# A change to a kernel

A Trainium2 kernel in Tile for eight cores. Each change is traced through the code before it is run; then its result is given, and at the end why.

## The inputs

From the reference program:

~~~python
D_MODEL = 1024
BATCH = 1
SEQ = 256
DEPTH = 2
N_MIXERS = 2
ATT_HEADS = 16
ATT_HEAD_DIM = D_MODEL // ATT_HEADS
MOBA_BLOCK = 256
MOBA_TOPK = 3
MOBA_Q_CHUNK = 64
RET_HEADS = 4
RET_KEY_DIM = D_MODEL // RET_HEADS
RET_VAL_DIM = 2 * RET_KEY_DIM
RET_CHUNK = 128
FFN_DIM = 2816
CONV_WIDTH = 3
LN_EPS = 1e-5
GN_EPS = 1e-5
DEEPNORM_ALPHA = (2.0 * DEPTH) ** 0.25
DEEPNORM_BETA = (8.0 * DEPTH) ** -0.25
N_ATT_LAYERS = (DEPTH + 1) // 2
N_RET_LAYERS = DEPTH // 2
NEG_INF = -1e30
kernel_name = "moba_retnet_interleaved_deepnorm_convffn"
_drawn_inputs = setup_float32
def setup_float32(seed: int = 0) -> dict:
    key = jax.random.key(0)
    ks = jax.random.split(key, 16)
    f32 = jnp.float32
    D, F = D_MODEL, FFN_DIM
    ret_in = 2 * RET_HEADS * RET_KEY_DIM + 2 * RET_HEADS * RET_VAL_DIM
    ret_v = RET_HEADS * RET_VAL_DIM
    def nrm(k, shape, fan_in, scale=1.0):
        return jax.random.normal(k, shape, f32) * (fan_in ** -0.5) * scale
    return {
        "x": jax.random.normal(ks[0], (BATCH, SEQ, D), f32),
        "att_w_in": nrm(ks[1], (N_ATT_LAYERS, D, 3 * D), D),
        "att_w_out": nrm(ks[2], (N_ATT_LAYERS, D, D), D, DEEPNORM_BETA),
        "ret_w_in": nrm(ks[3], (N_RET_LAYERS, D, ret_in), D),
        "ret_w_out": nrm(ks[4], (N_RET_LAYERS, ret_v, D), ret_v, DEEPNORM_BETA),
        "ret_gn_g": 1.0 + 0.02 * jax.random.normal(ks[5], (N_RET_LAYERS, ret_v), f32),
        "ret_gn_b": 0.02 * jax.random.normal(ks[6], (N_RET_LAYERS, ret_v), f32),
        "mix_ln_g": 1.0 + 0.02 * jax.random.normal(ks[7], (DEPTH, D), f32),
        "mix_ln_b": 0.02 * jax.random.normal(ks[8], (DEPTH, D), f32),
        "ffn_ln_g": 1.0 + 0.02 * jax.random.normal(ks[9], (DEPTH, D), f32),
        "ffn_ln_b": 0.02 * jax.random.normal(ks[10], (DEPTH, D), f32),
        "ffn_w_up": nrm(ks[11], (DEPTH, D, 2 * F), D),
        "ffn_conv_w": nrm(ks[12], (DEPTH, CONV_WIDTH, 2 * F), CONV_WIDTH),
        "ffn_conv_b": 0.02 * jax.random.normal(ks[13], (DEPTH, 2 * F), f32),
        "ffn_w_down": nrm(ks[14], (DEPTH, F, D), F, DEEPNORM_BETA),
    }
def setup_float32(seed=0):
    import zlib
    import numpy as np
    out = dict(_drawn_inputs(seed))
    spreads = {}
    factors = {'ret_gn_g': 8.0, 'ret_gn_b': 8.0, 'ffn_conv_b': 5.871}
    for name, (base, spread) in spreads.items():
        noise = np.random.default_rng([zlib.crc32(name.encode()), seed]).standard_normal(out[name].shape)
        drawn = base * np.exp(spread * noise) if base else spread * noise
        out[name] = __import__('jax').numpy.asarray(drawn.astype(out[name].dtype))
    for name, factor in factors.items():
        out[name] = (out[name] * factor).astype(out[name].dtype)
    return out
def setup_inputs():
    return {k: jnp.asarray(v).astype(jnp.bfloat16) for k, v in setup_float32(0).items()}
~~~

## The kernel

This version passes the check below. Parts that the changes do not touch are left out, as marked.

~~~python
import ml_dtypes
import numpy as np
from concourse import mybir
import concourse.bass as bass
from concourse.masks import make_identity
A = mybir.AluOpType
AF = mybir.ActivationFunctionType
AX = mybir.AxisListType
BF = mybir.dt.bfloat16
F32 = mybir.dt.float32
ALPHA = 4.0 ** 0.25
# ... lines 12 to 18 stand in the diff
    t = np.zeros((8, 128, 272), np.float32)
    for c in range(8):
        h = c // 2
        t[c, :, c] = 1.0
        t[c, :, 8 + 2 * h : 10 + 2 * h] = 1.0
# ... lines 24 to 38 left out
def kernel(tc, ins, outs):
    nc = tc.nc
    out = outs[0]
    V, S, G, T = nc.vector, nc.scalar, nc.gpsimd, nc.tensor
# ... lines 43 to 45 left out
    with (
        tc.sbuf_pool(name="cst", bufs=1) as P,
        tc.sbuf_pool(name="tmp", bufs=1) as W,
        tc.psum_pool(name="pmm", bufs=1) as PM,
        tc.psum_pool(name="psm", bufs=1) as PS,
    ):
        xn = P.tile([128, 2, 1024], BF, name="xn")
        xo = P.tile([128, 2, 128], BF, name="xo")
# ... lines 54 to 60 stand in the diff
        kb = P.tile([128, 2, 256], BF, name="kb")
        tri = P.tile([128, 128], BF, name="tri")
        one3 = P.tile([128, 1], BF, name="one3")
        oner = P.tile([128, 128], BF, name="oner")
        rows = P.tile([128, 128], BF, name="rows")
        gbrow = P.tile([128, 1024], BF, name="gbrow")
        idb = P.tile([128, 128], BF, name="idb")
        idf = P.tile([128, 128], F32, name="idf")
        exps = P.tile([128, 2], F32, name="exps")
        vT = P.tile([128, 128], BF, name="vT")
        vTf = P.tile([128, 128], F32, name="vTf")
# ... lines 72 to 75 left out
        def follow(ins_, dep):
            tc.add_manual_dep(
                ins_.ins, dep.ins.name,
# ... lines 79 to 81 left out
        def D(out, in_):
# ... lines 83 to 85 left out
            bulk.append(ins_)
            return ins_
        make_identity(nc, idb[:])
        G.memset(tri[:], 0.0)
        G.affine_select(out=tri[:], in_=tri[:], compare_op=A.is_ge, fill=-1e30, base=0, pattern=[[-1, 128]], channel_multiplier=1)
        x2 = ins["x"][0].rearrange("(h p) d -> h p d", p=128)
        wi = ins["att_w_in"][0].rearrange("(k p) (s c) -> s p k c", p=128, s=3)
# ... lines 93 to 110 left out
        for nm in ("mix_ln_g", "mix_ln_b", "ffn_ln_g", "ffn_ln_b"):
            D2(out=rows[r : r + 16, :], in_=ins[nm].rearrange("l (k c) -> (l k) c", c=128))
# ... lines 113 to 126 left out
        for nm in ("ret_gn_g", "ret_gn_b"):
            nc.sync.dma_start(out=rows[r : r + 2, :], in_=ins[nm][0, bass.ds(pid * 256, 256)].rearrange("(t c) -> t c", c=128))
# ... lines 129 to 140 left out
        D(out=xo[:], in_=ins["x"][0].rearrange("(h p) d -> p h d", p=128)[:, :, bass.ds(pid * 128, 128)])
        wo = ins["att_w_out"][0].rearrange("(k p) c -> p k c", p=128)
# ... lines 143 to 149 left out
            V.memset(cn[:, j, 1:2], -1.0 / n)
        def load_ffn(i):
            wu = ins["ffn_w_up"][i].rearrange("(k p) f -> p k f", p=128)
            ls = []
            for s in range(2):
# ... lines 155 to 163 stand in the diff
        late = load_ffn(0)
        for s, off in enumerate((hd * 256, hd * 256 + 1024, pid * 256 + 4096, pid * 256 + 2048)):
            for kh in range(2):
                late.append((w_ret[:, kh * 4 : kh * 4 + 4, s, :], wr[:, kh * 4 : kh * 4 + 4, bass.ds(off, 256)]))
        late.append((cst[:, 16:272], ct[:, 16:272]))
        wro = ins["ret_w_out"][0].rearrange("(k p) c -> p k c", p=128)
        for kh in range(4):
            late.append((w_ro[:, kh * 4 : kh * 4 + 4, :], wro[:, kh * 4 : kh * 4 + 4, bass.ds(pid * 128, 128)]))
        late += load_ffn(1)
        shared = []
        def rbuf(shape, dt, nm):
            t = P.tile(shape, dt, name=nm)
            shared.append(t)
            return t
# ... lines 178 to 187 stand in the diff
                sm = cc.sems[next(semi)]
                n = cc.remote_dma_broadcast_einops(dst, src, remote_sem=sm, repeat=pat)
                cc.wait_inc(sm, n, acquire=[dst])
            def a2a(dst, src):
# ... lines 192 to 194 left out
            own = P.tile([128, 8], F32, name="own")
            acol = P.tile([128, 3, 4], F32, name="acol")
            hcol = P.tile([128, 4], F32, name="hcol")
            xT = P.tile([128, 2, 8, 128], BF, name="xT")
            xr = P.tile([128, 2, 128], F32, name="xr")
            xrg = P.tile([128, 2, 128], F32, name="xrg")
# ... lines 201 to 204 left out
            rq = P.tile([128, 2, 256], BF, name="rq")
            rk = P.tile([128, 2, 256], BF, name="rk")
            rv = P.tile([128, 2, 256], BF, name="rv")
            pair = cst[:, 8:16].unsqueeze(2).to_broadcast([128, 8, 3])
# ... lines 209 to 215 stand in the diff
                def reg(fn):
                    assert name not in STEPS, name
                    STEPS[name] = fn
                    return fn
                return reg
            sv = {}
# ... lines 222 to 228 stand in the diff
                warm(f"S.w{j}", n, tag)
            def later(j):
                @step(f"S.l{j}")
                def _():
                    D(*late[j])
            for j in range(len(late)):
                later(j)
            @step("S.mz")
            def _():
                V.memset(qz[:], 0.0)
                V.memset(vz[:], 0.0)
            @step("S.mw")
            def _():
                V.memset(gbrow[:], 0.0)
            @step("S.dw")
            def _():
                for u, sfx in enumerate(("_g", "_b")):
                    nc.sync.dma_start(out=gbrow[u : u + 1, :], in_=ins["ffn_ln" + sfx][1:2, :])
            @step("S.mg")
            def _():
                V.memset(gbp[:], 0.0)
            @step("S.ms")
# ... lines 251 to 255 left out
            @step("S.ms0")
            def _():
                V.memset(sr_up[0][:], 0.0)
            @step("S.ms1")
            def _():
                V.memset(sr_up[1][:], 0.0)
            @step("S.ms2")
            def _():
                V.memset(sr_ret[:], 0.0)
            @step("S.ms3")
            def _():
                V.memset(rbt[:, 2:8, :], 0.0)
                V.memset(us[1][:, :, 0:2], 0.0)
            @step("S.ms4")
            def _():
                V.memset(w_up[1][:, :, :, 352:384], 0.0)
            @step("S.idf")
            def _():
                V.tensor_copy(idf[:], idb[:])
            @step("S.xo")
            def _():
                sv["xo"] = PS.tile([128, 2, 128], BF, name="pxo", tag="sB")
# ... lines 278 to 280 left out
            def _():
                V.tensor_scalar(xr[:], sv["xo"][:], ALPHA, None, op0=A.mult)
            @step("S.pv")
            def _():
                sv["pv"] = PS.tile([128, 128], BF, name="pv", tag="sB")
                T.transpose(sv["pv"][:], rows[:], idb[:])
            @step("S.pve")
            def _():
                V.tensor_copy(vT[:], sv["pv"][:])
                V.tensor_copy(vTf[:], sv["pv"][:])
# ... lines 291 to 305 left out
            def _():
                V.tensor_scalar(xrg[:], xr[:], col(OWN["mix_ln_g", 0]), None, op0=A.mult)
            chain = [("mix_ln", 0), ("ffn_ln", 0), ("mix_ln", 1), ("ffn_ln", 1)]
            def cols_of(j):
                @step(f"S.col{j}")
                def _():
                    nm, l = chain[j]
                    nm2, l2 = chain[j + 1]
# ... lines 314 to 319 left out
            def _():
                for j, nm in enumerate(("ret_gn_g", "ret_gn_b")):
                    V.tensor_scalar(hcol[:, 2 * j : 2 * j + 2], vTf[:, OWN[nm] : OWN[nm] + 2], 0.5, None, op0=A.mult)
# ... lines 323 to 340 left out
            def v_rows(kh):
                @step("S.rv" + "ab"[kh])
                def _():
                    if kh == 0:
                        sv["psr"] = PM.tile([128, 256], F32, name="psr", tag="mA1")
# ... lines 346 to 350 left out
            def _():
                S.activation(sr_ret[:, 6:8, :], sv["psr"][:], AF.Copy)
            def half(h):
                X = "AB"[h]
                TS = "s" + X
                hs = slice(h * 128, h * 128 + 128)
                B = {}
                def tmp(shape, dt, nm):
                    return W.tile(shape, dt, name=nm, tag=nm + X)
                def mmt(shape, dt, nm, slot):
                    return PM.tile(shape, dt, name=nm, tag=f"m{X}{slot}")
                ZN = 130 if h == 0 else 128
                def col_steps(pre, s, src, dst):
# ... lines 364 to 366 left out
                    def _():
                        B["cx", s] = tmp([128, 3, 2], BF, f"cx{s}")
                        V.tensor_copy(B["cx", s][:], src()[:, :, 128:130])
                    @step(f"{pre}ct{s}")
                    def _():
                        if s == 0:
                            B["sT"] = mmt([128, 2, 3, 128], BF, "sT", 2)
                        for j in range(3):
                            T.transpose(B["sT"][0:2, s, j, :], B["cx", s][:, j, :], idb[:])
                    @step(f"{pre}ce{s}")
                    def _():
                        S.activation(dst, B["sT"][0:2, s, :, :], AF.Copy)
                def smt(shape, dt, nm):
                    return PS.tile(shape, dt, name=nm, tag=TS)
                def stat_steps(pre, src, n, j, dst, masked):
                    @step(pre + "ps")
                    def _():
                        zt, sq = src()
                        B["pst"] = pst = smt([128, 3], F32, "pst")
                        for d in range(n):
                            T.matmul(pst[:, 0:1], sq[:, d, :], cn[:, j, 0:1], start=(d == 0), stop=(d == n - 1))
                        for d in range(n):
                            T.matmul(pst[:, 1:3], zt[:, d, :], cn[:, j, 0:2], start=(d == 0), stop=(d == n - 1))
                    @step(pre + "st")
                    def _():
                        if masked:
                            B["st"] = tmp([128, 8, 3], F32, "stm")
                            V.tensor_tensor(B["st"][:], B["pst"][:].unsqueeze(1).to_broadcast([128, 8, 3]), pair, op=A.mult)
                        else:
                            B["st"] = tmp([128, 3], F32, "st")
                            sv[pre + "st"] = V.tensor_copy(B["st"][:], B["pst"][:])
                    @step(pre + "sx")
                    def _():
                        (a2a if masked else gather)(dst[:], B["st"][:])
                def recv_steps(pre, recv, ri, rows_too=True):
                    @step(pre + "sr")
                    def _():
                        B["rr"] = rr = W.tile([128, 5], F32, name="rr", tag=f"rr{X}", bufs=2)
                        V.tensor_reduce(rr[:, 0:3], recv[:].rearrange("p r c -> p c r"), axis=AX.X, op=A.add)
                        B["ve"] = ve = tmp([128, 1], F32, "ve")
                        V.scalar_tensor_tensor(ve[:], rr[:, 1:2], rr[:, 2:3], rr[:, 0:1], op0=A.mult, op1=A.add)
                        V.tensor_scalar(ve[:], ve[:], EPS, EPS, op0=A.add, op1=A.max)
                    if not rows_too:
                        @step(pre + "pw")
                        def _():
                            G.tensor_tensor(B["rr"][:, 4:5], B["ve"][:], exps[:, 0:1], op=A.pow)
                        @step(pre + "bm")
                        def _():
                            B["pb"] = smt([128, 2, 128], F32, "pb")
                            T.matmul(B["pb"][:, 0, :], B["rr"][:, 2:3].to_broadcast([128, 128]), idf[:], start=True, stop=True)
                        @step(pre + "bme")
                        def _():
                            B["nm"] = tmp([128, 128], F32, "nmu")[:]
                            S.activation(B["nm"], B["pb"][:, 0, :], AF.Copy)
                        @step(pre + "br")
                        def _():
                            T.matmul(B["pb"][:, 1, :], B["rr"][:, 4:5].to_broadcast([128, 128]), idf[:], start=True, stop=True)
                        @step(pre + "bre")
                        def _():
                            B["rs"] = tmp([128, 128], F32, "rstd")[:]
                            S.activation(B["rs"], B["pb"][:, 1, :], AF.Copy)
                        return
                    @step(pre + "rm")
                    def _():
                        B["r3"] = tmp([128, 3], BF, "r3")
                        V.tensor_copy(B["r3"][:, 0:1], B["rr"][:, 2:3])
                    @step(pre + "pw")
                    def _():
                        G.tensor_tensor(B["r3"][:, 2:3], B["ve"][:], exps[:, 0:1], op=A.pow)
                    @step(pre + "sd")
                    def _():
                        V.tensor_tensor(B["r3"][:, 1:2], B["ve"][:], B["r3"][:, 2:3], op=A.mult)
                    @step(pre + "br")
                    def _():
                        B["pb"] = smt([128, 3, 128], F32, "pb")
                        T.matmul(B["pb"][0:3, 2, :], B["r3"][:], idb[:], start=True, stop=True)
                    @step(pre + "rw")
                    def _():
                        B["rb"] = rbt[:, ri, :]
                        S.activation(rbt[0:3, ri, :], B["pb"][0:3, 2, :], AF.Copy)
                    @step(pre + "bc")
                    def _():
                        for u, r in ((0, 2), (1, 0)):
                            T.matmul(B["pb"][:, u, :], idb[:, r : r + 1].to_broadcast([128, 128]), rbt[:, ri, :], start=True, stop=True)
                    @step(pre + "bre")
                    def _():
                        B["bc"] = W.tile([128, 2, 128], F32, name="bc", tag="bc" + X)
                        S.activation(B["bc"][:], B["pb"][:, 0:2, :], AF.Copy)
                        B["rs"] = B["bc"][:, 0, :]
                        B["nm"] = B["bc"][:, 1, :]
                def res_steps(pre, j):
                    @step(pre + "ra")
                    def _():
                        B["ra"] = tmp([128, 128], F32, "ra")
                        RA.tensor_tensor(B["ra"][:], B["z"][:, 0, :], B["nm"], op=A.add)
                    @step(pre + "rb")
                    def _():
                        RA.tensor_tensor(B["ra"][:], B["ra"][:], B["rs"], op=A.mult)
                    @step(pre + "ro")
                    def _():
                        B["ro"] = tmp([128, 2, 128], F32, "ro")
                        for u in (1, 0):
                            S.activation(B["ro"][:, u, :], B["ra"][:], AF.Identity, bias=acol[:, j, 2 * u + 1 : 2 * u + 2], scale=acol[:, j, 2 * u : 2 * u + 1])
                def z_steps(pre, i, res, gcol):
                    @step(pre + "zg")
                    def _():
                        B["zg"] = tmp([128, 128], BF, "zg")
                        sv[pre + "zg"] = V.scalar_tensor_tensor(B["zg"][:], B["py"][:], gcol, res()[1], op0=A.mult, op1=A.add)
                    @step(pre + "zx")
                    def _():
                        gather(R_z[i][h][:, :, 0:128], B["zg"][:])
                    @step(pre + "z")
                    def _():
                        B["z"] = tmp([128, 1, 128], F32, "z")
                        V.tensor_tensor(B["z"][:, 0, :], B["py"][:], res()[0], op=A.add)
# ... lines 482 to 509 left out
                def _():
                    for i in range(2):
                        V.tensor_scalar(qz[i * 64 : i * 64 + 64, i, hs], B["pq"][i * 64 : i * 64 + 64, :], 0.125, None, op0=A.mult)
# ... lines 513 to 518 left out
                def _():
                    S.activation(kT[:, hs], B["pk"][:], AF.Copy)
# ... lines 521 to 526 left out
                def _():
                    for i in range(2):
                        S.activation(vz[:, h, i, i * 64 : i * 64 + 64], B["pv"][:, i * 64 : i * 64 + 64], AF.Copy)
# ... lines 530 to 538 left out
                def _():
                    for i in range(2):
                        T.matmul(B["ps"][:, i, 0:nk], qz[:, i, hs], kT[:, 0:nk], start=False, stop=(i == 1), skip_group_check=True)
                @step(p0 + "mx")
                def _():
                    B["nmx"] = tmp([128, 2], F32, "nmx")
                    V.tensor_reduce(B["nmx"][:], B["ps"][:, :, 0:nk], axis=AX.X, op=A.max, negate=True)
# ... lines 546 to 553 left out
                    def _():
                        S.activation(dum[:], B["su"][:, 0:1], AF.Gelu)
# ... lines 556 to 561 left out
                        V.tensor_scalar(B["pn"][:, i, 0:nk], B["pe"][:, i, 0:nk], rs[:, i : i + 1], None, op0=A.mult)
# ... lines 563 to 569 left out
                def _():
                    B["pT"] = tmp([128, 2, 2, 128], BF, "pT")
                    V.tensor_copy(B["pT"][:, :, 0 : h + 1, :], B["ptp"][:, :, 0 : h + 1, :])
# ... lines 573 to 581 left out
                def _():
                    B["ao"] = tmp([128, 128], BF, "ao")
                    sv[X + ".a.oe"] = S.activation(B["ao"][:], B["po"][:], AF.Copy)
                @step(p0 + "ox")
                def _():
                    gather(R_o[h][:], B["ao"][:])
                @step(p0 + "y")
                def _():
                    B["py"] = smt([128, 128], F32, "py")
                    for k in range(8):
                        T.matmul(B["py"][:], w_o[:, k, :], R_o[h][:, k, :], start=(k == 0), stop=(k == 7))
                z_steps(p0, 0, lambda: (xr[:, h, :], xrg[:, h, :]), col(OWN["mix_ln_g", 0]))
                def ffn(l, zi, zo, gcol):
                    p0 = f"{X}.f{l}."
                    sr, u, zr = sr_up[l], us[l], R_z[zi][h]
                    def up(s, j):
                        def go():
                            if j == 0:
                                B["pu", s] = mmt([128, 3, ZN], F32, "pu", s)
                            for k in range(8):
                                T.matmul(B["pu", s][:, j, :], w_up[l][:, k, s, j * 128 : j * 128 + 128], zr[:, k, :],
# ... lines 603 to 605 left out
                    for s in range(2):
                        for j in range(3):
                            up(s, j)
                        col_steps(p0, s, lambda s=s: B["pu", s], sr[0:2, s, :])
                    def corr(s):
                        @step(f"{p0}k{s}")
                        def _():
                            for j in range(3):
                                T.matmul(B["pu", s][:, j, 0:128], sr[:, s, j * 128 : j * 128 + 128], B["rb"],
                                         start=False, stop=(j == 2), skip_group_check=True)
                        @step(f"{p0}ue{s}")
                        def _():
                            V.tensor_tensor(u[:, s * 3 : s * 3 + 3, 2 + h * 128 : 130 + h * 128], B["pu", s][:, :, 0:128],
                                            B["rs"].unsqueeze(1).to_broadcast([128, 3, 128]), op=A.mult)
                        @step(f"{p0}c{s}")
                        def _():
                            B["pc", s] = p = mmt([128, 3, 128], F32, "pc", 2 - 2 * s)
                            for t in range(3):
                                for w in range(3):
                                    T.matmul(p[:, t, :], dgi(l, s, t, w),
# ... lines 626 to 672 stand in the diff
                    p0 = f"{X}.r."
                    zr = R_z[1][h]
                    recv_steps(p0, R_s[1][h], 2 + h)
                    def proj(b, j):
                        def go():
                            if j == 0:
                                B["rp", b] = mmt([128, 3, ZN], F32, "prp", b)
                            m = b * 3 + j
                            for k in range(8):
                                T.matmul(B["rp", b][:, j, :], w_ret[:, k, m // 2, (m % 2) * 128 : (m % 2) * 128 + 128], zr[:, k, :],
                                         start=(j == 0 and k == 0), stop=False, skip_group_check=True)
                        step(f"{p0}p{b}{j}")(go)
                    for b in range(2):
                        for j in range(3):
                            proj(b, j)
                        col_steps(p0, b, lambda b=b: B["rp", b], sr_ret[0:2, b * 3 : b * 3 + 3, :])
                    def pcorr(b):
                        @step(f"{p0}k{b}")
                        def _():
                            for j in range(3):
                                T.matmul(B["rp", b][:, j, 0:128], sr_ret[:, b * 3 + j, :], B["rb"],
# ... lines 694 to 697 left out
                    def _():
                        B["rpv"] = mmt([128, 256], F32, "prv", 2)
                        for k in range(8):
                            T.matmul(B["rpv"][:], zr[:, k, 0:128], w_ret[:, k, 3, :], start=(k == 0), stop=False)
                    @step(p0 + "rc")
                    def _():
                        B["rc"] = tmp([128, 1], F32, "rc")
                        V.tensor_copy(B["rc"][:], B["r3"][:, 2:3])
                    @step(p0 + "kv")
                    def _():
                        T.matmul(B["rpv"][:], B["rb"], sr_ret[:, 6:8, :], start=False, stop=True)
                    def rstd2():
                        return B["rs"].unsqueeze(1).to_broadcast([128, 2, 128])
                    @step(p0 + "qe")
                    def _():
                        V.tensor_tensor(rq[:, :, hs], B["rp", 0][:, 0:2, 0:128], rstd2(), op=A.mult)
                    @step(p0 + "ke")
                    def _():
                        V.tensor_tensor(rk[:, 0, hs], B["rp", 0][:, 2, 0:128], B["rs"], op=A.mult)
                        V.tensor_tensor(rk[:, 1, hs], B["rp", 1][:, 0, 0:128], B["rs"], op=A.mult)
                    @step(p0 + "ve")
                    def _():
                        S.activation(rv[:, h, :], B["rpv"][:], AF.Copy, scale=B["rc"][:])
                    @step(p0 + "gge")
                    def _():
                        B["gg"] = tmp([128, 2, 128], F32, "gg")
                        V.tensor_tensor(B["gg"][:], B["rp", 1][:, 1:3, 0:128], rstd2(), op=A.mult)
# ... lines 725 to 745 left out
                    def _():
                        B["rof"] = tmp([128, 2, 128], BF, "rof")
                        S.activation(B["rof"][:], B["rpo"][:], AF.Copy)
                    @step(p0 + "oq")
                    def _():
                        B["rsq"] = tmp([128, 2, 128], BF, "rsq")
                        S.activation(B["rsq"][:], B["rpo"][:], AF.Square)
# ... lines 753 to 755 left out
                    def _():
                        B["th"] = tmp([128, 2, 128], F32, "th")
                        S.activation(B["th"][:], B["gg"][:], AF.Tanh, scale=0.5)
                    @step(p0 + "sg")
                    def _():
                        V.scalar_tensor_tensor(B["gg"][:], B["th"][:], 1.0, B["gg"][:], op0=A.add, op1=A.mult)
# ... lines 762 to 770 left out
                        V.tensor_tensor(B["om"][:], B["rof"][:], B["nm"].unsqueeze(1).to_broadcast([128, 2, 128]), op=A.add)
                        for t in range(2):
                            V.scalar_tensor_tensor(B["om"][:, t, :], B["gg"][:, t, :], hcol[:, t : t + 1], B["om"][:, t, :], op0=A.mult, op1=A.mult)
# ... lines 774 to 776 left out
                            V.tensor_tensor(B["om"][:, t, :], B["om"][:, t, :], B["rs"], op=A.mult)
# ... lines 778 to 780 left out
                        def _():
                            gather(R_r[h][t][:], B["og", t][:])
# ... lines 783 to 790 left out
                    z_steps(p0, 2, lambda: (B["ro"][:, 0, :], B["ro"][:, 1, :]), col(OWN["mix_ln_g", 1]))
# ... lines 792 to 794 left out
                def tr(b):
                    @step(f"{p0}t{b}")
                    def _():
                        B["pf", b] = mmt([128, 512], F32, "pf", 1 + b)
                        for k in range(4):
                            T.matmul(B["pf", b][:, k * 128 : k * 128 + 128], R_z[3][h][:, b * 4 + k, :], idb[:], start=(k == 0), stop=False, skip_group_check=True)
                tr(0)
                tr(1)
                @step(p0 + "sr")
                def _():
                    B["rr"] = rr = W.tile([128, 5], F32, name="rr", tag=f"rr{X}", bufs=2)
                    V.tensor_reduce(rr[:, 0:3], R_s[3][h][:].rearrange("p r c -> p c r"), axis=AX.X, op=A.add)
                    B["ve"] = ve = tmp([128, 1], F32, "ve")
                    V.scalar_tensor_tensor(ve[:], rr[:, 1:2], rr[:, 2:3], rr[:, 0:1], op0=A.mult, op1=A.add)
                    V.tensor_scalar(ve[:], ve[:], EPS, EPS, op0=A.add, op1=A.max)
                @step(p0 + "pw")
                def _():
                    G.tensor_tensor(B["rr"][:, 4:5], B["ve"][:], exps[:, 0:1], op=A.pow)
                @step(p0 + "sd")
                def _():
                    V.tensor_tensor(B["rr"][:, 3:4], B["ve"][:], B["rr"][:, 4:5], op=A.mult)
                @step(p0 + "br")
                def _():
                    B["pb"] = smt([128, 128], F32, "pbe")
                    T.transpose(B["pb"][0:2, :], B["rr"][:, 2:4], idf[:])
                @step(p0 + "rw")
                def _():
                    V.tensor_copy(rbt[0:2, 6 + h, :], B["pb"][0:2, :])
                def fin(b):
                    @step(f"{p0}k{b}")
                    def _():
                        T.matmul(B["pf", b][:], rbt[:, 6 + h, :], gbrow[:, b * 512 : b * 512 + 512], start=False, stop=True, skip_group_check=True)
                    @step(f"{p0}f{b}")
                    def _():
                        B["of", b] = of = tmp([128, 512], BF, f"of{b}")
                        if b == 0:
                            S.activation(of[:], B["pf", b][:], AF.Copy, scale=B["rr"][:, 4:5])
                        else:
                            V.tensor_scalar(of[:], B["pf", b][:], B["rr"][:, 4:5], None, op0=A.mult)
                    @step(f"{p0}s{b}")
                    def _():
                        nc.sync.dma_start(out=out[0, h * 128 : h * 128 + 128, b * 512 : b * 512 + 512], in_=B["of", b][:])
                fin(0)
                fin(1)
# ... lines 839 to 891 stand in the diff
            with tc.manual_schedule(engines={ET.PE, ET.DVE, ET.Activation, ET.Pool, ET.SP}):
                for nm in ORDER:
                    STEPS[nm]()
~~~

## The check

Each version is built for the chip and then run in the instruction-level simulator with its race detector on. The run must end, and the outputs must be finite and agree with the reference within bounds. A version can fail by a data race, a semaphore race, a deadlock, NaN or inf, wrong values, a read of memory that it has not written, or a refusal by the build. The simulator fills memory that was never written with NaN and refuses most reads of bytes that still belong to an earlier tile. Tile gives a tile its slot at its first write; tiles of one tag take their slots in the order in which the code first writes them, while other ready work may be reordered; a deadlock over slots is found when the kernel is built.

## Change 1, to the kernel above

~~~diff
--- before.py
+++ after.py
@@ -12,7 +12,7 @@
 EIGHT = ("core_a", "core_b", "hbm")
 EPS = 1e-5
 def input_shard_spec():
-    return {"ffn_w_down": (None, EIGHT, None)}
+    return {"ffn_w_down": (None, None, EIGHT)}
 def _const_table():
     q = np.arange(128)[None, :].astype(np.float64)
     k = np.arange(128)[:, None].astype(np.float64)
@@ -54,7 +54,7 @@
         w_in = P.tile([128, 8, 3, 128], BF, name="w_in")
         w_o = P.tile([128, 8, 128], BF, name="w_o")
         w_up = [P.tile([128, 8, 2, 384], BF, name=f"w_up{i}") for i in range(2)]
-        w_dn = [P.tile([128, 3, 1024], BF, name=f"w_dn{i}") for i in range(2)]
+        w_dn = [P.tile([128, 3, 8, 128], BF, name=f"w_dn{i}") for i in range(2)]
         w_ret = P.tile([128, 8, 4, 256], BF, name="w_ret")
         w_ro = P.tile([128, 16, 128], BF, name="w_ro")
         cst = P.tile([128, 272], F32, name="cst")
@@ -155,9 +155,11 @@
                 for kh in range(4):
                     ls.append((w_up[i][:, kh * 2 : kh * 2 + 2, s, 0:352],
                                wu[:, kh * 2 : kh * 2 + 2, bass.ds(pid * 352 + s * 2816, 352)]))
+            wd = ins["ffn_w_down"][i].rearrange("(r f) c -> f r c", r=8)
             for t in range(3):
                 n = 128 if t < 2 else 96
-                ls.append((w_dn[i][0:n, t, :], ins["ffn_w_down"][i, t * 128 : t * 128 + n, :]))
+                for rh in range(2):
+                    ls.append((w_dn[i][0:n, t, rh * 4 : rh * 4 + 4, :], wd[t * 128 : t * 128 + n, rh * 4 : rh * 4 + 4, :]))
             return ls
         hd = nc.sync.snap(pid // 2)
         wr = ins["ret_w_in"][0].rearrange("(k p) f -> p k f", p=128)
@@ -178,10 +180,10 @@
         R_o = [rbuf([128, 8, 128], BF, f"R_o{h}") for h in range(2)]
         R_z = [[rbuf([128, 8, 130 if h == 0 and i < 3 else 128], BF, f"R_z{i}_{h}") for h in range(2)] for i in range(4)]
         R_s = [[rbuf([128, 8, 3], F32, f"R_s{i}_{h}") for h in range(2)] for i in range(4)]
-        R_f = [[rbuf([128, 8, 128], BF, f"R_f{i}_{h}") for h in range(2)] for i in range(2)]
+        R_f = [[[rbuf([128, 8, 128], BF, f"R_f{i}_{h}_{t}") for t in range(3)] for h in range(2)] for i in range(2)]
         R_g = [rbuf([128, 8, 3], F32, f"R_g{h}") for h in range(2)]
         R_r = [[rbuf([128, 8, 128], BF, f"R_r{h}_{t}") for t in range(2)] for h in range(2)]
-        NS = 2 * (1 + 4 + 4 + 2 + 1 + 2)
+        NS = 2 * (1 + 4 + 4 + 6 + 1 + 2)
         with tc.collective(replica_groups=[list(range(8))], shared_outs=[t[:] for t in shared], sems=NS) as cc:
             semi = iter(range(NS))
             def gather(dst, src, pat="R p f -> S p R f"):
@@ -209,7 +211,7 @@
             dum = P.tile([128, 1], F32, name="dum")
             def col(r):
                 return own[:, r : r + 1]
-            WARM = [(22, "sA"), (8, "sB")] + [(4, "mA2")] * 12
+            WARM = [(22, "sA"), (8, "sB")] + [(4, "mA2")] * 10
             RA = V
             STEPS = {}
             def step(name):
@@ -222,7 +224,9 @@
             def warm(nm, n, tag):
                 @step(nm)
                 def _():
-                    pw = (PS if tag[0] == "s" else PM).tile([128, 128], F32, name="pwarm", tag=tag)
+                    if tag != "mA2" or "warm" not in sv:
+                        sv["warm"] = (PS if tag[0] == "s" else PM).tile([128, 128], F32, name="pwarm", tag=tag)
+                    pw = sv["warm"] if tag == "mA2" else sv.pop("warm")
                     for _ in range(n):
                         T.matmul(pw[:], oner[:], oner[:], start=True, stop=True)
             for j, (n, tag) in enumerate(WARM):
@@ -626,47 +630,30 @@
                                              u[:, s * 3 + t, w + h * 128 : w + h * 128 + 128], start=(w == 0), stop=(w == 2))
                     corr(0)
                     corr(1)
-                    @step(p0 + "ge")
-                    def _():
-                        B["ga"] = tmp([128, 3, 128], BF, "ga")
-                        for t in range(3):
+                    def hidden(t):
+                        n = 128 if t < 2 else 96
+                        @step(f"{p0}ge{t}")
+                        def _():
+                            B["ga", t] = tmp([128, 128], BF, f"ga{t}")
                             c = CB[l, 0][t]
-                            S.activation(B["ga"][:, t, :], B["pc", 0][:, t, :], AF.Gelu, bias=vTf[:, c : c + 1])
-                    @step(p0 + "hd")
-                    def _():
-                        B["hid"] = tmp([128, 3, 128], BF, "hid")
-                        for t in range(3):
+                            S.activation(B["ga", t][:], B["pc", 0][:, t, :], AF.Gelu, bias=vTf[:, c : c + 1])
+                        @step(f"{p0}hd{t}")
+                        def _():
+                            B["hid", t] = tmp([128, 128], BF, f"hid{t}")
                             c = CB[l, 1][t]
-                            V.scalar_tensor_tensor(B["hid"][:, t, :], B["pc", 1][:, t, :], vTf[:, c : c + 1], B["ga"][:, t, :], op0=A.add, op1=A.mult)
-                    def down(b, c0, nc_):
-                        @step(f"{p0}d{b}")
-                        def _():
-                            if b == 0:
-                                B["pa"] = tmp([128, 8, 128], BF, "pa")
-                            B["pd", b] = p = mmt([128, nc_, 128], F32, "pd", (b + 1) % 3)
-                            for c in range(nc_):
-                                for t in range(3):
-                                    n = 128 if t < 2 else 96
-                                    cs = (c0 + c) * 128
-                                    T.matmul(p[:, c, :], w_dn[l][0:n, t, cs : cs + 128], B["hid"][0:n, t, :], start=(t == 0), stop=(t == 2))
-                        @step(f"{p0}de{b}")
-                        def _():
-                            if b == 1:
-                                V.tensor_copy(B["pa"][:, c0 : c0 + nc_, :], B["pd", b][:])
-                            else:
-                                S.activation(B["pa"][:, c0 : c0 + nc_, :], B["pd", b][:], AF.Copy)
-                    down(0, 0, 4)
-                    down(1, 4, 2)
-                    down(2, 6, 2)
-                    @step(p0 + "dx")
-                    def _():
-                        a2a(R_f[l][h][:], B["pa"][:])
+                            V.scalar_tensor_tensor(B["hid", t][:], B["pc", 1][:, t, :], vTf[:, c : c + 1], B["ga", t][:], op0=A.add, op1=A.mult)
+                        @step(f"{p0}dx{t}")
+                        def _():
+                            gather(R_f[l][h][t][0:n], B["hid", t][0:n])
+                        @step(f"{p0}y{t}")
+                        def _():
+                            if t == 0:
+                                B["py"] = smt([128, 128], F32, "py")
+                            for r in range(8):
+                                T.matmul(B["py"][:], w_dn[l][0:n, t, r, :], R_f[l][h][t][0:n, r, :], start=(t == 0 and r == 0), stop=(t == 2 and r == 7))
+                    for t in range(3):
+                        hidden(t)
                     res_steps(p0, 0 if l == 0 else 2)
-                    @step(p0 + "y")
-                    def _():
-                        B["py"] = smt([128, 128], F32, "py")
-                        for k in range(8):
-                            T.matmul(B["py"][:], idb[:], R_f[l][h][:, k, :], start=(k == 0), stop=(k == 7))
                     z_steps(p0, zo, lambda: (B["ro"][:, 0, :], B["ro"][:, 1, :]), gcol)
                 ffn(0, 0, 1, col(OWN["ffn_ln_g", 0]))
                 def retention():
@@ -839,53 +826,54 @@
             half(0)
             half(1)
             ORDER = (
-                "S.w0 S.ms3 S.mz S.ms0 S.ms2 S.ms1 A.a.x1 S.mw A.a.x0 S.idf "
-                "A.a.xe1 S.ms4 A.a.xe0 S.mg S.ms A.a.q A.a.qe A.a.k A.a.ke S.l0 "
-                "A.a.sb A.a.sc B.a.x0 A.a.mx B.a.x1 B.a.xe0 A.a.ex S.w1 B.a.xe1 S.l1 "
-                "A.a.pn A.a.v S.l2 B.a.q A.a.ve A.a.pt B.a.k B.a.qe A.a.pte B.a.sb "
-                "S.l3 B.a.ke A.a.o S.pv B.a.v S.l4 A.a.oe S.pve A.a.ox B.a.sc "
-                "S.l5 S.gb B.a.ve S.xo S.w2 S.dg011 S.w3 S.xoe B.a.mx S.w4 "
-                "S.dg010 S.w5 S.l6 S.own B.a.ex S.l7 S.xrg S.col0 A.a.y S.l8 "
-                "S.dg001 S.dg012 A.a.zg A.a.z A.a.zx B.a.pn A.a.zq S.l9 S.gt A.a.ps "
-                "S.hcol S.l10 B.a.pt A.a.st S.col2 A.a.sx S.l11 B.a.pte S.col1 B.a.o "
-                "S.dg000 S.w6 B.a.oe S.w7 S.dg002 B.a.ox A.f0.u00 S.l12 A.f0.u10 A.f0.u01 "
-                "A.f0.sr S.l13 A.f0.u02 A.f0.rm S.l14 A.f0.pw A.f0.u11 A.f0.cx0 A.f0.ct0 A.f0.sd "
-                "B.a.y S.l15 A.f0.ce0 A.f0.br A.f0.u12 B.a.z A.f0.rw B.a.zg B.a.zq A.f0.bc "
-                "A.f0.k0 A.f0.cx1 B.a.zx A.f0.bre B.a.ps S.l16 A.f0.ct1 B.a.st A.f0.ue0 A.f0.ce1 "
-                "B.a.sx S.l17 A.f0.ra A.f0.k1 A.f0.c0 A.f0.rb A.f0.ue1 S.l18 A.f0.ro A.f0.c1 "
-                "A.f0.ge B.f0.u00 S.l19 B.f0.u01 A.f0.hd B.f0.u10 B.f0.sr S.l20 A.f0.d0 B.f0.rm "
-                "B.f0.pw S.l21 A.f0.d1 A.f0.de0 B.f0.sd A.f0.d2 A.f0.de1 S.l22 B.f0.br B.f0.u02 "
-                "A.f0.de2 B.f0.rw A.f0.dx S.l23 B.f0.k0 B.f0.bc B.f0.u11 B.f0.bre B.f0.u12 B.f0.ue0 "
-                "S.l24 B.f0.k1 B.f0.ra B.f0.c0 B.f0.ue1 S.l25 S.rva B.f0.rb B.f0.ge S.dg101 "
-                "S.l26 A.f0.y S.dg102 B.f0.ro B.f0.c1 A.f0.zg A.f0.z S.rvb A.f0.zx B.f0.hd "
-                "S.l27 A.f0.zq S.w8 S.rve A.f0.ps S.l28 S.w9 A.f0.st B.f0.d0 S.dg112 "
-                "S.l29 A.f0.sx S.dg110 B.f0.d1 B.f0.de0 S.dg100 B.f0.d2 B.f0.de1 S.l30 A.r.p00 "
-                "B.f0.de2 S.dg111 A.r.p01 B.f0.dx A.r.p10 S.l31 A.r.p11 A.r.sr S.l32 A.r.v "
-                "A.r.rm S.l33 A.r.pw A.r.sd A.r.rc A.r.p12 S.l34 A.r.br B.f0.y A.r.cx1 "
-                "A.r.rw A.r.kv A.r.p02 B.f0.z A.r.ve B.f0.zg S.dw A.r.bc B.f0.zq S.w10 "
-                "B.f0.zx A.r.cx0 A.r.bre B.f0.ps A.r.ct0 A.r.ra A.r.ct1 A.r.ce0 A.r.rb B.f0.st "
-                "A.r.ce1 A.r.k0 B.f0.sx A.r.ro A.r.k1 A.r.qe S.w11 A.r.gge B.r.p10 A.r.ke "
-                "A.r.th B.r.p11 B.r.sr A.r.sc B.r.rm B.r.p00 A.r.sg B.r.pw A.r.rp B.r.p01 "
-                "A.r.sb B.r.sd B.r.rc B.r.br B.r.p02 B.r.rw B.r.bc B.r.p12 B.r.bre A.r.o "
-                "B.r.ra B.r.k0 B.r.k1 A.r.oq B.r.rb B.r.v A.r.oe B.r.ke B.r.ro B.r.gge "
-                "B.r.qe B.r.kv B.r.th A.r.gps B.r.ve B.r.sc A.r.gst S.w12 B.r.sg A.r.gsx "
-                "S.w13 B.r.rp B.r.sb B.r.o A.r.gsr B.r.oe B.r.oq A.r.gbm A.r.gpw B.r.gps "
-                "A.r.gbme B.r.gst A.r.gbr A.r.om B.r.gsx A.r.gbre B.r.gsr A.r.og0 B.r.gbm B.r.gpw "
-                "A.r.og1 B.r.gbme A.r.rx0 B.r.gbr B.r.om A.r.rx1 B.r.gbre B.r.og0 A.r.y0 B.r.og1 "
-                "B.r.rx0 A.r.y1 B.r.rx1 A.r.zg A.r.z A.r.zx B.r.y0 A.r.zq A.r.ps B.r.y1 "
-                "A.r.st A.r.sx B.r.z A.f1.u00 B.r.zg B.r.zq A.f1.u01 A.f1.sr B.r.zx A.f1.u02 "
-                "A.f1.rm A.f1.pw B.r.ps A.f1.u10 B.r.st A.f1.sd A.f1.cx0 B.r.sx A.f1.u11 A.f1.ct0 "
-                "B.f1.u00 B.f1.sr A.f1.ce0 A.f1.u12 B.f1.rm B.f1.pw A.f1.br B.f1.u01 A.f1.cx1 A.f1.rw "
-                "B.f1.sd B.f1.br A.f1.ct1 B.f1.u02 A.f1.ce1 A.f1.bc B.f1.rw A.f1.k1 B.f1.bc A.f1.bre "
-                "B.f1.k0 B.f1.u10 B.f1.bre A.f1.ra B.f1.ra A.f1.k0 B.f1.rb B.f1.u11 A.f1.ue0 B.f1.ro "
-                "B.f1.u12 A.f1.ue1 A.f1.c0 A.f1.rb B.f1.ue0 B.f1.k1 A.f1.c1 A.f1.ge B.f1.ue1 B.f1.c0 "
-                "A.f1.ro A.f1.hd B.f1.c1 B.f1.ge A.f1.d0 B.f1.hd A.f1.d1 A.f1.de0 A.f1.d2 A.f1.de1 "
-                "B.f1.d0 A.f1.de2 A.f1.dx B.f1.d1 B.f1.de0 B.f1.d2 B.f1.de1 B.f1.de2 B.f1.dx A.f1.y "
-                "A.f1.zg A.f1.z A.f1.zx A.f1.zq B.f1.y A.f1.ps B.f1.z A.f1.st B.f1.zg B.f1.zq "
-                "A.e.t0 A.f1.sx B.f1.zx B.f1.ps A.e.t1 B.f1.st A.e.sr B.f1.sx A.e.pw B.e.t1 "
-                "B.e.sr B.e.t0 A.e.sd A.e.br B.e.pw A.e.rw A.e.k0 B.e.sd B.e.br A.e.k1 "
-                "A.e.f0 B.e.rw A.e.f1 B.e.k0 A.e.s0 B.e.k1 B.e.f0 A.e.s1 B.e.f1 B.e.s0 "
-                "B.e.s1 "
+                "S.w0 S.mw S.mz S.ms3 S.idf S.ms4 S.mg A.a.x0 S.ms A.a.x1 "
+                "A.a.xe0 S.ms1 A.a.xe1 S.ms2 S.ms0 A.a.q A.a.qe A.a.k S.l0 A.a.sb "
+                "A.a.ke A.a.sc B.a.x0 A.a.mx B.a.x1 B.a.xe0 A.a.ex A.a.v S.w1 S.l1 "
+                "A.a.ve A.a.pn B.a.xe1 S.l2 S.pv S.w2 S.pve A.a.pt B.a.q S.own "
+                "S.dg012 B.a.k A.a.pte B.a.qe S.l3 A.a.o B.a.sb B.a.ke S.gb A.a.oe "
+                "S.xo S.l4 S.dg011 B.a.v A.a.ox S.col0 S.l5 B.a.sc S.xoe B.a.ve "
+                "S.w3 S.dg010 B.a.mx S.w4 S.w5 S.w6 S.xrg B.a.ex S.w7 S.l6 "
+                "S.col1 S.w8 S.hcol S.dg000 S.w9 S.l7 S.w10 S.gt B.a.pn A.a.y "
+                "S.l8 S.w11 A.a.z B.a.pt A.a.zg A.a.zq B.a.pte A.a.zx S.l9 S.col2 "
+                "B.a.o S.l10 S.dg001 A.a.ps B.a.oe A.a.st S.l11 S.dg002 B.a.ox A.a.sx "
+                "A.f0.u00 S.l12 A.f0.u01 S.l13 A.f0.u02 S.l14 A.f0.u10 A.f0.cx0 A.f0.sr S.l15 "
+                "A.f0.u11 A.f0.rm A.f0.u12 A.f0.pw A.f0.ct0 B.a.y S.l16 A.f0.cx1 A.f0.sd A.f0.ce0 "
+                "A.f0.br A.f0.ct1 S.l17 B.a.z A.f0.rw B.a.zg A.f0.ce1 A.f0.bc A.f0.k0 A.f0.bre "
+                "B.a.zx A.f0.k1 S.l18 B.a.zq A.f0.ra A.f0.ue0 B.a.ps A.f0.ue1 A.f0.c0 S.l19 "
+                "B.a.st A.f0.rb A.f0.c1 B.a.sx A.f0.ge1 S.l20 A.f0.ge0 A.f0.ro A.f0.hd1 A.f0.hd0 "
+                "B.f0.u00 S.l21 A.f0.dx1 A.f0.dx0 A.f0.ge2 B.f0.u01 A.f0.hd2 B.f0.u02 A.f0.dx2 S.l22 "
+                "B.f0.u10 B.f0.sr B.f0.u11 B.f0.rm S.l23 B.f0.pw B.f0.u12 B.f0.sd S.l24 B.f0.br "
+                "S.rva B.f0.rw B.f0.k0 B.f0.k1 B.f0.bc S.l25 S.rvb B.f0.bre B.f0.ra A.f0.y0 "
+                "S.rve B.f0.ue0 A.f0.y1 B.f0.rb B.f0.ue1 A.f0.y2 B.f0.ro B.f0.c0 A.f0.z S.l26 "
+                "A.f0.zg A.f0.zq B.f0.c1 S.dg102 A.f0.zx B.f0.ge2 S.l27 B.f0.ge0 A.f0.ps S.dg112 "
+                "B.f0.ge1 S.l28 B.f0.hd0 B.f0.hd2 B.f0.dx0 B.f0.hd1 B.f0.dx2 A.f0.st S.dg101 B.f0.dx1 "
+                "A.f0.sx S.l29 S.dg111 A.r.p00 S.l30 S.dg100 A.r.p01 S.dg110 A.r.p02 S.l31 "
+                "A.r.p10 S.l32 A.r.cx0 B.f0.y0 A.r.sr B.f0.y1 A.r.rm A.r.pw B.f0.y2 S.l33 "
+                "A.r.rc A.r.sd A.r.br A.r.p11 S.l34 B.f0.zg A.r.rw B.f0.z A.r.p12 B.f0.zx "
+                "S.l35 B.f0.zq A.r.ct0 A.r.cx1 B.f0.ps A.r.ce0 A.r.ct1 B.f0.st A.r.bc A.r.ce1 "
+                "B.f0.sx A.r.k0 S.l36 A.r.bre A.r.k1 A.r.v A.r.ra S.dw A.r.qe A.r.ke "
+                "B.r.p00 S.l37 A.r.gge A.r.kv S.l38 A.r.rb A.r.sc A.r.th B.r.p10 B.r.sr "
+                "A.r.ve B.r.p11 A.r.ro A.r.sg S.l39 B.r.pw B.r.rm A.r.rp B.r.p12 A.r.sb "
+                "B.r.rc S.l40 B.r.sd A.r.o B.r.br B.r.p01 A.r.oe A.r.oq B.r.p02 B.r.rw "
+                "A.r.gps B.r.k1 B.r.bc A.r.gst B.r.v A.r.gsx B.r.bre B.r.gge B.r.kv A.r.gsr "
+                "B.r.th B.r.k0 B.r.ve B.r.qe A.r.gbm A.r.gpw B.r.ke A.r.gbme A.r.om A.r.gbr "
+                "B.r.sc A.r.gbre B.r.rp A.r.og0 B.r.o A.r.og1 B.r.oq A.r.rx0 B.r.oe B.r.sg "
+                "B.r.gps A.r.rx1 B.r.ra B.r.sb B.r.rb B.r.gst B.r.ro B.r.gsx A.r.y0 A.r.y1 "
+                "B.r.gsr B.r.gpw B.r.gbm A.r.zg A.r.z B.r.gbr B.r.gbme A.r.zx A.r.zq B.r.om "
+                "A.r.ps B.r.gbre A.r.st B.r.og1 A.r.sx A.f1.u10 B.r.og0 B.r.rx1 A.f1.u11 A.f1.sr "
+                "B.r.rx0 A.f1.u12 A.f1.rm A.f1.u00 A.f1.pw A.f1.cx1 A.f1.u01 A.f1.sd A.f1.u02 B.r.y0 "
+                "A.f1.cx0 B.r.y1 A.f1.br A.f1.ct0 B.r.zg A.f1.rw A.f1.ct1 B.r.z A.f1.ce0 A.f1.bc "
+                "B.r.zx B.r.zq A.f1.k0 A.f1.bre B.r.ps A.f1.ce1 A.f1.ra B.r.st A.f1.k1 A.f1.rb "
+                "B.r.sx A.f1.ue0 B.f1.u10 A.f1.ro A.f1.ue1 B.f1.u11 B.f1.sr B.f1.u12 B.f1.rm A.f1.c0 "
+                "B.f1.pw A.f1.c1 B.f1.sd A.f1.ge2 A.f1.ge1 B.f1.br B.f1.u00 A.f1.ge0 A.f1.hd2 B.f1.rw "
+                "A.f1.hd0 B.f1.bc A.f1.dx2 B.f1.u01 A.f1.hd1 B.f1.bre A.f1.dx0 A.f1.dx1 B.f1.u02 B.f1.ra "
+                "B.f1.rb B.f1.k0 B.f1.k1 B.f1.ro B.f1.ue0 B.f1.ue1 B.f1.c0 B.f1.c1 B.f1.ge1 B.f1.ge0 "
+                "A.f1.y0 B.f1.ge2 B.f1.hd1 B.f1.hd0 A.f1.y1 B.f1.dx1 B.f1.hd2 B.f1.dx0 A.f1.y2 B.f1.dx2 "
+                "A.f1.z A.f1.zg A.f1.zq A.f1.zx A.f1.ps A.f1.st B.f1.y0 A.f1.sx B.f1.y1 B.f1.y2 "
+                "A.e.sr A.e.t1 A.e.t0 B.f1.z A.e.pw B.f1.zg B.f1.zq B.f1.zx B.f1.ps A.e.sd "
+                "A.e.br B.f1.st B.f1.sx A.e.rw A.e.k0 A.e.k1 A.e.f0 B.e.t0 B.e.sr B.e.t1 "
+                "A.e.s0 A.e.f1 B.e.pw A.e.s1 B.e.sd B.e.br B.e.rw B.e.k0 B.e.k1 B.e.f0 "
+                "B.e.f1 B.e.s0 B.e.s1 "
             ).split()
             assert sorted(ORDER) == sorted(STEPS), set(ORDER) ^ set(STEPS)
             ET = mybir.EngineType
~~~

### Trace

1. The diff, in order.
 - `input_shard_spec`: `ffn_w_down` is sharded on its columns instead of its rows.
 - `w_dn` becomes `[128, 3, 8, 128]`, and its loads go from 3 to 6 per layer.
 - `R_f` becomes three tiles per layer and half, and `NS` goes from 28 to 36.
 - `WARM` has 10 entries on `mA2` instead of 12, and the `mA2` warm steps share one tile.
 - In `ffn`, `ge`, `hd`, `dx` and `y` are split per `t`. The `down` steps, `pa` and its `a2a` go, and `hid` is gathered (tags `ga{t}`, `hid{t}`, `py` on `sA`/`sB`).
 - `ORDER` is rewritten throughout.

2. Shard and load. With 128 local columns, `ins["ffn_w_down"][i]` is [2816, 128], and `"(r f) c -> f r c"` with r=8 gives f=352. Trips: t=0 takes rows 0..127, t=1 takes 128..255, t=2 takes 256..351 (n=96), each for r 0..3 and 4..7. `w_up` uses `pid * 352`, so rank r holds hidden rows r*352 onward, which agrees. Size per partition is 3*8*128*2 = 6144 bytes, as before.

3. Number of late loads. One `load_ffn` gives 8 + 6 = 14. The list is 14 + 8 + 1 + 4 + 14 = 41, and `ORDER` names S.l0 to S.l40. `w_dn[0]` is l8..l13, before `A.f0.y0`. The v columns of `w_ret` are l20 and l21, before `S.rva`. `w_dn[1]` is l35..l40, before `A.f1.y0`. Each read follows its writer.

4. Gather and matmul. `gather(R_f[l][h][t][0:n], B["hid", t][0:n])` fills partitions 0..n-1 of all eight blocks. `y{t}` reads `w_dn[l][0:n, t, r, :]` and `R_f[l][h][t][0:n, r, :]`, so rows 96..127 of t=2 are read nowhere. The product is [128 own columns, 128 tokens], the shape the old sum through `idb` gave. `start` is true only for t=0, r=0 and `stop` for t=2, r=7. In every half `ORDER` puts y0, y1, y2 in sequence. The group owns one bank, and the Trainium skill's PSUM page says that one `first_mm` clears the bits of the bank and later matmuls add.

5. Can another `sA` or `sB` tile enter between y0 and y2? For A.f0 the steps between are `S.rve B.f0.ue0`, then `B.f0.rb B.f0.ue1`, and none takes `sA`. For B.f0 they are `A.r.sr`, `A.r.rm`, `A.r.pw`; none takes `sB`. For A.f1, `B.f1.ge2`, `B.f1.hd1`, `B.f1.dx1` and the like allocate no `sA`. B.f1 has `A.f1.sx` between. The group closes intact.

6. Semaphores and space. Gathers per half are o 1, z 4, s 4, f 6, r 2, and with the one `a2a` of g that is 18; twice that is 36 = `NS`. `R_f` grows by 8 tiles of 2048 bytes, while `pa` frees 4096; the total cannot be formed because declarations are left out.

7. Hidden steps. `hd{t}` follows `ge{t}` for each t, for example `A.f0.ge1 A.f0.ge0 A.f0.ro A.f0.hd1 A.f0.hd0`. `pc` 0 is on slot 2 and `pc` 1 on slot 0; the next `mA0` user, `A.r.p00`, comes after `A.f0.hd2`. `ga` and `hid` are new names, each written whole at its own t before it is read.

8. Warm tile. w0 and w1 make a tile and pop it. w2 makes the `mA2` tile, and w3..w11 keep writing it. Could a tile of `mA2` be first written between w2 and w11? The printed `mA2` users are `sT`, `pc` 0, `prv` and `pf` 1, and the earliest, `A.f0.ct0`, follows `S.w11`. The slots of `A.a.pt` and `A.a.o`, which do lie between, are left out, so a slot deadlock is possible but not shown.

9. `ORDER` against the Python state in `B`. The steps are called in `ORDER`, so a tile made in one step must exist before another step names it. In `recv_steps`, `rm` executes `B["r3"] = tmp([128, 3], BF, "r3")` and writes column 0. `pw` executes `G.tensor_tensor(B["r3"][:, 2:3], ...)`, and `sd` writes column 1 from column 2. The needed order is sr, rm, pw, sd, br. By phase:
 - A.f0: `A.f0.sr ... A.f0.rm A.f0.u12 A.f0.pw ... A.f0.sd`, in order.
 - B.f0: `B.f0.sr B.f0.u11 B.f0.rm S.l23 B.f0.pw`, in order.
 - A.r: `A.r.rm A.r.pw ... A.r.rc A.r.sd`, in order.
 - A.f1 and B.f1: rm before pw, in order.
 - B.r: `B.r.sr A.r.ve B.r.p11 A.r.ro A.r.sg S.l39 B.r.pw B.r.rm A.r.rp B.r.p12 A.r.sb B.r.rc S.l40 B.r.sd`. Here pw comes before rm.

10. B.r followed through. At `B.r.pw`, `B["r3"]` is still the tile that `B.f0.rm` made, so no key error arises. GpSimd writes column 2 of that old tile. `B.r.rm` then makes a new `r3` tile on tag `r3B`, which has one buffer, and VectorE writes only column 0. The new tile waits for the old one's release, which includes the pw write, so nothing deadlocks.

11. `B.r.rc` runs `V.tensor_copy(B["rc"][:], B["r3"][:, 2:3])` on the new tile. Does any step write column 2 of it first? Only `pw` writes that column, and `pw` is called once for this phase, already against the old tile. `B.r.sd` reads the same column, and `B.r.br` feeds all three columns to the PE. The bytes of column 2 were last written as part of the earlier tile, so the reads meet data that belongs to another tile. The old order had `B.r.rm B.r.p00 A.r.sg B.r.pw`.

12. Other reorderings of `B`. `B.r.ra` and `B.r.rb` precede `B.r.gbme` and `B.r.gbre`, which rebind `nm` and `rs`. `B.r.qe`, `B.r.ke` and `B.r.gge` read `rs` before that too. `ro` precedes `z` in each phase. No second fault of this kind appears.

13. Weighing. The down projection, gathers and counts hold. The warm tile is a possible slot problem that unprinted lines decide. The swap of `B.r.pw` and `B.r.rm` is certain on every schedule: `B.r.rc` reads a column of the new `r3` tile that nothing wrote. The forecast is a refusal of that read by the simulator, as bytes still belonging to an earlier tile.

Verdict before the run: it reads memory that it has not written, or goes out of bounds (chance of passing: 4 in 100).

### Result

The version read memory that it had not written, or went out of bounds.

~~~text
concourse.bass_interp.WorkerFailure: Worker process crashed during simulation: 1 (exit code 1), 2 (exit code 1), 5 (exit code 1), 8 (exit code 1)
Worker 1 raised RuntimeError: Attempt to read data for sbuf tensor r3_1118 (id: 160) accessed memory that's potentially conflicting with
- r3_775 (line 363, id: 127)
(The other workers' errors are in this exception's `raised`, and on stderr.)
~~~

## Trying a fix

Step 11 found this fault, with steps 9 and 10. `r3_1118` is the tile that `B.r.rm` makes, whose column 2 no step writes. `r3_775` is the earlier tile on those bytes, and line 363 belongs to it. `B.r.rm` has to precede `B.r.pw`.

~~~diff
--- before.py
+++ after.py
@@ -854,5 +854,5 @@
                 "B.f0.sx A.r.k0 S.l36 A.r.bre A.r.k1 A.r.v A.r.ra S.dw A.r.qe A.r.ke "
                 "B.r.p00 S.l37 A.r.gge A.r.kv S.l38 A.r.rb A.r.sc A.r.th B.r.p10 B.r.sr "
-                "A.r.ve B.r.p11 A.r.ro A.r.sg S.l39 B.r.pw B.r.rm A.r.rp B.r.p12 A.r.sb "
+                "A.r.ve B.r.p11 A.r.ro A.r.sg S.l39 B.r.rm B.r.pw A.r.rp B.r.p12 A.r.sb "
                 "B.r.rc S.l40 B.r.sd A.r.o B.r.br B.r.p01 A.r.oe A.r.oq B.r.p02 B.r.rw "
                 "A.r.gps B.r.k1 B.r.bc A.r.gst B.r.v A.r.gsx B.r.bre B.r.gge B.r.kv A.r.gsr "
~~~

`B.r.pw` now writes column 2 of the new tile before `B.r.rc`, `B.r.sd` and `B.r.br` read it, as in the other phases. No count or size moves, and the build had already placed every slot, so a deadlock is unlikely. The remaining risk is a later fault that the crash hid, in the second layer's gathers, the epilogue or the final values; the printed order there shows none. Chance of passing: 88 in 100.

The patched version passed the check.

The run confirms that `B.r.pw` behind `B.r.rm` removes the refusal, and that no later fault was hidden; the patched version was not run on a chip. The patch cures the fault and gives up no part of the change. `B.r.rm` could also stand earlier, anywhere between `B.r.sr` and `B.r.pw`.

## Why change 1 failed

The deciding rule is the checker's: most reads, that of `B.r.rc` among them, are refused while their bytes still belong to an earlier tile. Before the change, `B.r.rm` stood ahead of `B.r.pw` in `ORDER`; nothing else protected these lines.

From the code, a chip would likely be unharmed. The tag has one buffer, so both tiles take the same bytes, and the new tile waits for `pw` on the old one. Column 2 would hold the right value. The patch no longer rests on the two tiles sharing one slot.

The trace in hindsight. The forecast was right, and for the right cause. Steps 9 to 11 decided it.

Step 7 is false in one quote: "A.f0.ge1 A.f0.ge0 A.f0.ro A.f0.hd1 A.f0.hd0" drops a step; the text has `A.f0.ge1 S.l20 A.f0.ge0`. Its finding stands. The recounts of 41 loads, 36 semaphores, 6144 bytes and 8 added tiles hold.

Step 6's open space total and step 8's slot doubt rested on left-out lines. The failing version was already built and simulated with both, and the patched version keeps them and passes, so neither is a fault.

To carry over. When a step order is rearranged and steps find tiles through a shared dictionary, check that the step creating each tile still runs before every step that is meant to write or read that tile, separately for each half and phase.
